# A change to a kernel

A Trainium2 kernel in raw Bass. Each change is traced through the code before it is run; then its result is given, and at the end why.

## The inputs

From the reference program:

~~~python
D_MODEL = 1024
BATCH = 1
SEQ = 256
DEPTH = 1
N_META = 16
ATTN_HEADS = 4
ATTN_HEAD_DIM = 64
ATTN_VALUE_DIM = 2 * ATTN_HEAD_DIM
ATTN_WIDTH = ATTN_HEADS * ATTN_VALUE_DIM
CONV_WIDTH = D_MODEL - ATTN_WIDTH
CONV_K = 3
MIX_WIDTH = ATTN_WIDTH + CONV_WIDTH
IN_PROJ_WIDTH = 3 * ATTN_WIDTH + 3 * CONV_WIDTH
N_EXPERTS = 16
EC_CAPACITY_FACTOR = 2
D_FF_EXPERT = 2 * D_MODEL
ROPE_THETA = 10000.0
Q_BLOCK = 128
NORM_EPS = 1e-6
N_BRANCHES = 4
BRANCH_WIDTH = 512
D_FF = 4 * D_MODEL
DN_HEADS = 4
DN_HEAD_DIM = 128
DN_CONV = 4
DN_CHUNK = 64
MLA_HEADS = 4
MLA_Q_RANK = 256
MLA_KV_RANK = 128
MLA_NOPE = 128
MLA_ROPE = 64
MLA_V = 128
MLA_QK_DIM = MLA_NOPE + MLA_ROPE
SG_GROUPS = 4
SG_GROUP_DIM = 128
SG_CHUNK = 128
FOX_HEADS = 4
FOX_HEAD_DIM = 128
D_IN = sum(IN_SPLITS)
_drawn_inputs = setup_inputs
def setup_inputs(seed=0):
    out = dict(first_inputs(seed))
    for name, value in second_inputs(seed + 1).items():
        if name != "x":
            out[name + "_2"] = value
    return out
def setup_inputs(seed=0):
    import zlib
    import numpy as np
    out = dict(_drawn_inputs(seed))
    spreads = {}
    factors = {'lambda_q1': 8.0,
     'attn_subln_g': 3.729,
     'ffn_norm_g': 3.964,
     'mla_q_norm_g_2': 6.351,
     'mla_kv_norm_g_2': 3.432,
     'mla_qk_q_g_2': 6.075,
     'mla_qk_k_g_2': 6.016,
     'fox_q_norm_g_2': 4.181,
     'fox_k_norm_g_2': 4.613,
     'dn_out_norm_g_2': 3.466,
     'sg_v_norm_g_2': 4.938,
     'sg_b_s_2': 3.411}
    for name, (base, spread) in spreads.items():
        noise = np.random.default_rng([zlib.crc32(name.encode()), seed]).standard_normal(out[name].shape)
        drawn = base * np.exp(spread * noise) if base else spread * noise
        out[name] = __import__('jax').numpy.asarray(drawn.astype(out[name].dtype))
    for name, factor in factors.items():
        out[name] = (out[name] * factor).astype(out[name].dtype)
    return out
~~~

## The kernel

This version passes the check below. Parts that the changes do not touch are left out, as marked.

~~~python
from contextlib import ExitStack
from itertools import cycle
import numpy as np
import concourse.bass as bass
from concourse import mybir
F32 = mybir.dt.float32
F32R = mybir.dt.float32r
I32 = mybir.dt.int32
ALU = mybir.AluOpType
ACT = mybir.ActivationFunctionType
AX = mybir.AxisListType.X
P = 128
# ... lines 13 to 16 left out
CAP = 34
# ... lines 18 to 95 left out
    def mark(self, name, *event, by=1):
        self.count[name] = self.count.get(name, 0) + by
        if not self.final:
            assert event not in self.value, event
        self.value[event] = (name, self.count[name])
        return self.sem(name), by
    def at(self, *event):
        if not self.final:
            return None, 0
        name, n = self.value[event]
        return self.sem(name), n
# ... lines 107 to 111 left out
    def wait_ge(self, sem, value):
        if sem is not None and self.reached.get(sem.name, 0) < value:
            self.e.wait_ge(sem, value)
            self.reached[sem.name] = value
class Rehearsal:
    def then_inc(self, sem, by):
        return self
# ... lines 119 to 123 left out
    def wait_ge(self, sem, value):
        return self
# ... lines 126 to 131 left out
        before, self.held[bank] = self.held.get(bank), tile
        self.where[tile] = bank
        return before
    def of(self, *tile):
        return self.where.get(tile, 0)
CHUNKS = (slice(0, 64), slice(64, 128))
# ... lines 138 to 142 left out
class Memory:
    def __init__(self, nc):
# ... lines 145 to 186 left out
        self.c4 = {key: small(4) for key in [(name, ti) for name in ("fq", "fk", "sg", "q", "k", "on") for ti in range(2)]}
# ... lines 188 to 193 left out
        at = [ring0]
# ... lines 195 to 202 left out
        at[0] = ring0 + 2048 * (WH_SLOT + 2)
# ... lines 204 to 217 left out
        at[0] = mix0
        self.qraw, self.t1, self.t2 = take("qraw", 2 * L, 2), take("t1", 2 * L, 2), take("t2", 2 * L, 2)
        at[0] = ar0
# ... lines 221 to 241 left out
        at[0] = ar0
# ... lines 243 to 246 left out
        at[0] = ar0 + 6272
# ... lines 248 to 258 left out
        at[0] = ring0
# ... lines 260 to 270 left out
        at[0] = raw0 + 1024 * RAW
        KW = take("KW", NK2 + NW2)
        self.KW, self.KT, self.VW = KW, KW[:, 0:NK2], KW[:, NK2:NK2 + NW2]
        at[0] = ring0 + 2048 * WP_SLOT
# ... lines 275 to 306 left out
        self.KD = KDT[:, 0:1024].rearrange("p (t h d) -> p t h d", t=2, h=4)
# ... lines 308 to 315 left out
        self.T4 = R1.rearrange("p (w h c) -> p w h c", w=4, h=4)
        self.LT, self.QK = eights(BTf[:, 0:512]), eights(BTf[:, 1024:1536])
        self.X, self.XT, self.T1, M0 = (eights(R4[:, 1024 * q:1024 * q + 512]) for q in range(4))
        self.M = [M0, eights(BTf[:, 2048:2560])]
        self.U, self.WT = eights(R4[:, 3072:4096]), eights(BTf[:, 2048:3072])
# ... lines 321 to 327 left out
        self.STs = [heads(R4[:, 1024:1536]), heads(R4[:, 0:512])]
        self.SD, self.VN = heads(R4[:, 512:1024]), heads(R4[:, 2048:2560])
        self.ON = R1[:, 2048:3072].rearrange("p (t h d) -> p t h d", t=2, h=4)
# ... lines 331 to 337 left out
        at[0] = big0
# ... lines 339 to 345 left out
        at[0] = big0 + 16384 + 4 * 256
# ... lines 347 to 350 left out
    def first_piece(self, j):
        i = j // 2
        if 8 <= j < 12:
            c = slice(1024 * (j % 2), 1024 * (j % 2) + 1024)
            return tuple(v.rearrange("p (k c) -> p k c", k=2) for v in (self.ring[i][:, c], self.wh[j % 5], self.ring_lo[i][:, c]))
        c = slice(128 * (j % 2), 128 * (j % 2) + 128)
# ... lines 357 to 361 left out
        at = (0, 2048, 2048, 0)[i] + m * 256
# ... lines 363 to 377 left out
def pe_program(pe, m, sig, banks):
    e, at, mark = pe.e, sig.at, sig.mark
    PS, ident = m.PS, m.ident
    def room(bank, *tile):
        before = banks.put(bank, *tile)
        if before is not None:
            pe.wait_ge(*at("out", *before))
        return bank
# ... lines 386 to 391 left out
    for ti, (c0, n) in enumerate(TT):
# ... lines 393 to 409 left out
        for ti in range(3):
# ... lines 411 to 420 left out
        for ti, (c0, n) in enumerate(TT):
# ... lines 422 to 424 left out
    def rotate(n):
        b = room(4 + n % 2, "rot", n)
        pe.wait_ge(*at("out", "kq", n))
        pe.wait_ge(*at("rotm"))
        e.matmul(PS[:, b, 0:L], m.rotm, m.qraw[:, n % 2, :], start=True, stop=True).then_inc(*mark("pe_proj", "in", "rot", n))
# ... lines 430 to 442 left out
        for ti, (c0, n) in enumerate(TT[:2]):
# ... lines 444 to 454 left out
    for ti in range(3):
# ... lines 456 to 465 left out
    def scores(u):
        ti, h = divmod(u, 4)
        if ti == 2:
            b = [room(2 * (u % 2) + i, "s", u, i) for i in range(2)]
            for h in range(4):
                for i in range(2):
                    rows, out = slice(64 * i, 64 * i + 64), slice(32 * h, 32 * h + 32)
# ... lines 473 to 478 left out
        for i in range(2):
# ... lines 480 to 483 left out
            rows = slice(64 * i, 64 * i + 64)
# ... lines 485 to 493 left out
        ti, h = divmod(u, 4)
# ... lines 495 to 573 left out
    def turn_rows(ti, b0, b1, halves=(0, 1)):
# ... lines 575 to 598 left out
        for ti in (0, 2):
# ... lines 600 to 627 left out
    for ti, (c0, n) in enumerate(TT):
        pe.wait_ge(*at("aff", ti))
        ins = e.transpose(PS[0:16, b, c0:c0 + n], m.af[0:n, ti, :], ident[0:n, 0:n])
# ... lines 631 to 637 left out
    for ti, (c0, n) in enumerate(TT[:2]):
        ins = e.transpose(PS[0:n, bm, ti * 16:ti * 16 + 16], m.wk[0:16, 1, c0:c0 + n], ident[0:16, 0:16])
# ... lines 640 to 642 left out
    for ti, (c0, n) in enumerate(TT[:2]):
        ins = e.transpose(PS[0:n, b, ti * 16:ti * 16 + 16], m.aT[0:16, c0:c0 + n], ident[0:16, 0:16])
# ... lines 645 to 650 left out
        for ti in range(2):
# ... lines 652 to 658 left out
    def gate_up(ex):
        r0 = CAP * ex
        for k in range(8):
# ... lines 662 to 670 left out
            for mat in range(2):
# ... lines 672 to 679 left out
                for q in range(2):
                    b = room(2 * mat + q, "gu", ex, q, mat) if k == 0 else 2 * mat + q
                    for g in range(2):
                        ins = e.matmul(PS[64 * g:64 * g + 64, b, :], m.XG[:, k, r0:r0 + 64],
                                       m.ring[s][:, (2 * g + q) * 512:(2 * g + q) * 512 + 512], start=(k == 0), stop=(k == 7))
                ins.then_inc(*mark("pe_moe", "used", slot))
    def gates(p):
        b = room(next(misc), "gt", p)
        for ti in range(2):
# ... lines 689 to 691 left out
    def scatter(p):
# ... lines 693 to 696 left out
        for i in range(4):
            ti, db = divmod(i, 2) if p == 8 else (i % 2, i // 2)
            rows = (slice(0, 128), slice(0, 64), slice(64 * db, 64 * db + 64))[max(p - 6, 0)]
            b = room((4, 5, 6, 7)[i] if p == 8 else next(misc), "sc", p, ti, db)
            e.matmul(PS[:, b, :], m.GT[rows, ti, :], m.Y[rows, db * 512:db * 512 + 512], start=True, stop=True).then_inc(*mark("pe_moe", "in", "sc", p, ti, db))
    def turn_hidden(ex):
        for q in range(2):
            b = room(next(misc), "ht", ex, q)
# ... lines 705 to 733 left out
    rot = cycle(range(6))
# ... lines 735 to 744 left out
    def tile_hT(n, *tile):
        v = [x.rearrange("p (k c) -> p k c", k=8) for x in piece(n)]
        b = room(next(rot), *tile)
# ... lines 748 to 767 left out
    def tile_sides(n, *tile):
        hi, lo = (x.rearrange("p (k c) -> p k c", k=8) for x in piece(n))
        b = room(next(ff_rot), *tile)
# ... lines 771 to 808 left out
    def turn4(srcs, after, *tile, rows=128):
        b = room(next(rot), *tile)
# ... lines 811 to 815 left out
    for ti in range(2):
        for q in range(3):
            if (ti, q) == (1, 1):
                nat(8)
            turn4([m.QT[:, 4 * q + h, ti * 128:ti * 128 + 128] for h in range(4)], [("silu", 11)], "N", ti, q).then_inc(*mark("pe_gdn", "in", "N", ti, q))
# ... lines 821 to 824 left out
    b = room(next(rot), "gc")
# ... lines 826 to 833 left out
    e.matmul(PS[:, b, 36:40], tri, m.lf[:, 1, :], start=False, stop=True).then_inc(*mark("pe_gdn", "in", "gc"))
    for q in range(2):
        b = room(next(rot), "dec", q)
        pe.wait_ge(*at("RB"))
        e.matmul(PS[:, b, 0:256], m.KT[:, K_BLK:K_BLK + 128], m.RBf[:, 256 * q:256 * q + 256], start=True, stop=True).then_inc(*mark("pe_gdn", "in", "dec", q))
    for s in range(9, 12):
        nat(s)
    for ti in range(2):
        for w, (src, name) in enumerate(((m.N[:, ti, 0:4], "qn"), (m.N[:, ti, 4:8], "kn"), (m.KB[:, ti], "kb"), (m.QD[:, ti], "qd"))):
            turned = [("out", "N", t_, q) for t_ in range(2) for q in range(3)]
            turn4([src[:, h, :] for h in range(4)], [(name, ti), *turned], "T4", ti, w).then_inc(*mark("pe_gdn", "in", "T4", ti, w))
# ... lines 845 to 847 left out
    for w, name in ((2, "LT"), (0, "QK")):
        for ti in range(2):
            b = room(next(rot), name, ti)
            for t_ in range(2):
                for w_ in range(4):
                    pe.wait_ge(*at("out", "T4", t_, w_))
            for h in range(4):
                for rows in CHUNKS:
                    block = slice(ti * 128 + rows.start, ti * 128 + rows.stop)
                    ins = e.matmul(PS[rows, b, h * 64:h * 64 + 64], m.T4[:, 1, h, block], m.T4[:, w, h, block], start=True, stop=True)
            ins.then_inc(*mark("pe_gdn", "in", name, ti))
    def turn_blocks(b, src, q):
        for r in range(4):
            for rows in CHUNKS:
# ... lines 862 to 864 left out
    for q in range(2):
        b = room(next(rot), "X0", q)
        pe.wait_ge(*at("level", 0))
        turn_blocks(b, m.M[0], q).then_inc(*mark("pe_gdn", "in", "X0", q))
    def eight(lhs, rhs, name, n, cols=64):
        for q in range(2):
            b = room(next(rot), name, n, q)
            for r in range(4):
                for rows in CHUNKS:
                    ins = e.matmul(PS[rows, b, r * cols:r * cols + cols], lhs(rows, 4 * q + r), rhs(rows, 4 * q + r), start=True, stop=True)
            ins.then_inc(*mark("pe_gdn", "in", name, n, q))
    def latent_turn(ti):
        b = room(next(rot), "ct", ti)
# ... lines 878 to 882 left out
    def sg_mix(ti):
        b = room(next(rot), "sgm", ti)
# ... lines 885 to 891 left out
    def fox_turn(ti, q):
        turn4([m.F[:, q, ti, 128 * h:128 * h + 128] for h in range(4)], [("fox normed", ti, q)], "ft", ti, q).then_inc(*mark("pe_side", "in", "ft", ti, q))
    def gate(n):
        tile_hT(P_GATE + n, "gate", n).then_inc(*mark("pe_c_proj", "in", "gate", n))
    def fill(n):
# ... lines 897 to 920 left out
        elif n == 9:
            nat(27)
            fox_turn(0, 0)
            gate(0)
            sg_turn(1)
            fox_turn(1, 0)
        else:
            gate(1)
    for n in range(1, 6):
# ... lines 930 to 934 left out
        if n > 1:
            b = [room(next(rot), "XT", n - 1, g) for g in range(2)]
            for q in range(2):
                pe.wait_ge(*at("out", "dX", n - 1, q))
                for i in range(4 * q, 4 * q + 4):
                    for g, rows in enumerate(CHUNKS):
                        ins = e.transpose(PS[0:64, b[g], i * 64:i * 64 + 64], m.X[rows, i, :], ident[rows, rows])
                        if i == 7:
                            ins.then_inc(*mark("pe_gdn", "in", "XT", n - 1, g))
        fill(2 * n)
        for q in range(2):
            pe.wait_ge(*at("out", "T1", n, q))
            if n == 1:
                pe.wait_ge(*at("XT 0"))
            else:
                for g in range(2):
                    pe.wait_ge(*at("out", "XT", n - 1, g))
        if n < 5:
            eight(lambda rows, r: m.XT[rows, r, :], lambda rows, r: m.T1[rows, r, :], "dX", n)
        else:
            eight(lambda rows, r: m.T1[rows, r, :], lambda rows, r: m.XT[rows, r, :], "dXT", n)
    gate(2)
    for q in range(2):
        pe.wait_ge(*at("out", "dXT", 5, q))
        pe.wait_ge(*at("out", "N", q, 2))
    eight(lambda rows, r: m.XT[rows, r, :], lambda rows, r: m.N[rows, r // 4, 8 + r % 4, :], "U", 0, 128)
    for ti in range(2):
        pe.wait_ge(*at("kg", ti))
    b = [room(next(rot), "W", 0, q) for q in range(2)]
    for r in range(8):
        for q, rows in enumerate(CHUNKS):
# ... lines 966 to 1007 stand in the diff
        for ti in range(2):
            for nb in range(2):
                b = room(next(rot), "mq", ti, nb)
                for t_ in range(2):
                    pe.wait_ge(*at("out", "ct", t_))
                for k in range(2):
                    ins = e.matmul(PS[:, b, 0:384], m.CT1[:, k, ti * 128:ti * 128 + 128],
                                   m.raw[(RAW_UQ + k) % RAW][:, 384 * nb:384 * nb + 384], start=(k == 0), stop=(k == 1))
                ins.then_inc(*mark("pe_side", "in", "mq", ti, nb))
    def latent_kv():
        pe.wait_ge(*at("raw", RAW_UKV))
        for ti in range(2):
            for nb in range(2):
                b = room(next(rot), "mkv", ti, nb)
                e.matmul(PS[:, b, 0:512], m.CT2[:, ti * 128:ti * 128 + 128], m.raw[RAW_UKV % RAW][:, 512 * nb:512 * nb + 512],
                         start=True, stop=True).then_inc(*mark("pe_side", "in", "mkv", ti, nb))
    def row_decay(h):
        b = room(next(rot), "rd", h)
        pe.wait_ge(*at("rows", h))
        e.matmul(PS[:, b, 0:256], one, m.R0, start=True, stop=False)
# ... lines 1028 to 1034 stand in the diff
    gate(7)
    latent_kv()
    on_turn(1)
    def score(u):
        fox, h, ti = UNITS[u]
        nk = 128 * ti + 128
        q0 = slice(ti * 128, ti * 128 + 128)
        b = room(next(rot), "sc2", u)
        if fox:
            for t_ in range(2):
                for q in range(2):
                    pe.wait_ge(*at("out", "ft", t_, q))
            ins = e.matmul(PS[:, b, 0:nk], m.FT[0][:, h, q0], m.FT[1][:, h, 0:nk], start=True, stop=True)
        else:
            for t_ in range(2):
                for name in ("q1", "q2", "k1", "k2"):
                    pe.wait_ge(*at("out", name, t_))
            e.matmul(PS[:, b, 0:nk], m.Q1[:, h, q0], m.K1[:, h, 0:nk], start=True, stop=False)
            ins = e.matmul(PS[:, b, 0:nk], m.Q2[0:64, h, q0], m.K2[0:64, h, 0:nk], start=False, stop=True)
        ins.then_inc(*mark("pe_attn2", "in", "sc2", u))
    def turn_scores(u):
        ti = UNITS[u][2]
        b = room(next(rot), "pt", u)
        pe.wait_ge(*at("probs", u))
        for kt in range(ti + 1):
            ins = e.transpose(PS[:, b, kt * 128:kt * 128 + 128], m.SCs[u % 4][:, kt * 128:kt * 128 + 128], ident)
        ins.then_inc(*mark("pe_attn2", "in", "pt", u))
    def value(u):
        fox, h, ti = UNITS[u]
        b = room(next(rot), "ov", u)
        pe.wait_ge(*at("out", "pt", u))
        if fox:
            for t_ in range(2):
                pe.wait_ge(*at("out", "nat", 6, t_))
# ... lines 1069 to 1078 left out
    for u in range(16):
# ... lines 1080 to 1084 left out
        gate(8 + u)
# ... lines 1086 to 1092 left out
    gate(24)
    value(15)
    for n in range(25, 32):
        gate(n)
    four = cycle(range(4))
    for i in range(4):
# ... lines 1099 to 1101 left out
        for mo in range(8):
            v = [x.rearrange("p (m k c) -> p m k c", m=2, k=4) for x in piece(P_BRANCH + 4 * i + mo // 2)]
            b = room(next(four), "br", i, mo)
# ... lines 1105 to 1136 left out
def act_program(act, m, sig, banks, t):
    e, at, mark, now = act.e, sig.at, sig.mark, sig.now
    PS, H = m.PS, m.H
# ... lines 1140 to 1158 left out
    def rows_hi(ti):
        c0, n = TT[ti]
        for half in range(2):
            k4 = slice(4 * half, 4 * half + 4)
# ... lines 1163 to 1174 left out
    for n in range(8):
        b = banks.of("kq", n)
        act.wait_ge(*at("in", "kq", n))
        if n > 1:
            act.wait_ge(*at("in", "rot", n - 2))
# ... lines 1180 to 1185 left out
        if n == 5:
# ... lines 1187 to 1190 left out
            act.wait_ge(*at("lambda sums"))
# ... lines 1192 to 1220 left out
    for ti in range(2):
# ... lines 1222 to 1295 left out
    for ti in (0, 2, 1):
# ... lines 1297 to 1341 left out
    def row_sums(src, c, *event):
        act.wait_ge(*now("act_sums"))
        e.activation(m.JKf, src, ACT.Square, accum_out=c).then_inc(*mark("act_sums", "sums", *event))
    for ti in range(2):
# ... lines 1346 to 1350 left out
    for ti in range(2):
# ... lines 1352 to 1379 left out
        for ti in range(2):
# ... lines 1381 to 1402 left out
    e.activation(m.spa, m.spa, ACT.Exp, scale=-1.0).then_inc(*mark("act_gdn", "sp exp"))
    act.wait_ge(*at("out", "nat", 0, 1))
    e.activation(m.beta, m.MS[:, :, 452:456], ACT.Exp, scale=-1.0).then_inc(*mark("act_gdn", "beta exp"))
    act.wait_ge(*at("kw2"))
    e.activation(m.ea, m.VW[:, W_ALOG:W_ALOG + 4], ACT.Exp).then_inc(*mark("act_gdn", "ea"))
    act.wait_ge(*at("sp one"))
    e.activation(m.spa, m.spa, ACT.Ln).then_inc(*mark("act_gdn", "sp ln"))
    nat(8)
    for ti in range(2):
        if ti == 1:
            act.wait_ge(*at("in", "N", 1, 0))
            e.copy(m.N[:, 1, 0:4, :], PS[:, banks.of("N", 1, 0), :].rearrange("p (g c) -> p g c", g=4)).then_inc(*mark("act_gdn", "out", "N", 1, 0))
        act.wait_ge(*at("in", "N", ti, 2))
        act.wait_ge(*at("beta"))
        for h in range(4):
            event = ("out", "N", ti, 2) if h == 3 else ("v part", ti, h)
            e.mul(m.N[:, ti, 8 + h, :], PS[:, banks.of("N", ti, 2), 128 * h:128 * h + 128], m.beta[:, ti, h:h + 1]).then_inc(*mark("act_gdn", *event))
    for ti in range(2):
# ... lines 1421 to 1424 left out
        e.activation(m.squares[:, ti], m.N[:, ti, 0:8, :], ACT.Square).then_inc(*mark("act_gdn", "qk squares", ti))
    act.wait_ge(*at("out", "gc"))
    e.activation(m.eg, m.GC[:, 0:8], ACT.Exp).then_inc(*mark("act_gdn", "eg"))
    act.wait_ge(*at("ed"))
    e.activation(m.ed, m.ed, ACT.Exp).then_inc(*mark("act_gdn", "ed exp"))
    e.activation(m.egl, m.GC[:, 16:32], ACT.Exp).then_inc(*mark("act_gdn", "egl"))
    def sums(parts, c, *event):
        for g, v in enumerate(parts):
            if g % 4 == 0:
                act.wait_ge(*now("act_sums"))
            said = ("sums", *event) if g == len(parts) - 1 else ("sum", g, *event)
            e.activation(m.JK[:, g % 4, 0:v.shape[1]], v, ACT.Square, accum_out=c[:, g:g + 1]).then_inc(*mark("act_sums", *said))
    hi(P_NAT + 12)
    for q in range(2):
        act.wait_ge(*at("out", "dec", q))
        e.activation(m.DT[:, 4 * q:4 * q + 4, :], m.DT[:, 4 * q:4 * q + 4, :], ACT.Exp).then_inc(*mark("act_gdn", "decay exp", q))
# ... lines 1441 to 1447 left out
    for ti in range(2):
        for w in (0, 2):
            act.wait_ge(*at("in", "T4", ti, w))
            e.copy(m.T4[:, w, :, ti * 128:ti * 128 + 128], PS[:, banks.of("T4", ti, w), :].rearrange("p (g c) -> p g c", g=4)).then_inc(*mark("act_gdn", "out", "T4", ti, w))
        nat(13 + ti)
    for ti in range(2):
        for name, dst, c in (("kg", m.KG, m.bg), ("kd", m.KD, m.ed)):
# ... lines 1455 to 1457 left out
            for h in range(4):
                event = (name, ti) if h == 3 else (name + " part", ti, h)
                e.mul(dst[:, ti, h, :], m.N[:, ti, 4 + h, :], c[:, 4 * ti + h:4 * ti + h + 1]).then_inc(*mark("act_gdn", *event))
    nat(15)
    for ti in range(2):
        act.wait_ge(*at("out", "nat", 0, ti))
        for name, a, z in (("cq", 0, 256), ("ckv", 256, 384), ("kr", 384, 448)):
            sums([m.MS[:, ti, a:z]], m.c1[name, ti], name, ti)
# ... lines 1466 to 1468 left out
    def gate(n):
        hi(P_GATE + n + 3)
        act.wait_ge(*at("in", "gate", n))
        if n < 8:
            for ti in range(2):
                act.wait_ge(*at("out", "QK", ti))
        else:
            for ti in range(2):
                act.wait_ge(*at("in", "bt", 0, ti))
        if n >= 24:
            act.wait_ge(*at("in", "rd", 3))
        if n >= 28:
            for ti in range(2):
                act.wait_ge(*at("in", "k1", ti))
        e.activation(m.gate_room(n // 8, n % 8), PS[:, banks.of("gate", n), 0:256], ACT.Tanh, scale=0.5).then_inc(*mark("act_gate", "out", "gate", n))
    def fill(n):
# ... lines 1485 to 1510 left out
        elif n == 9:
            nat(27)
            gate(0)
            sg_turn(1)
        else:
            gate(1)
    def sg_sums(ti):
        act.wait_ge(*at("out", "nat", 3, ti))
        sums([m.SV[:, ti, 128 * g:128 * g + 128] for g in range(4)], m.c4["sg", ti], "sg", ti)
    def fox_sums(ti, q):
        name = ("fq", "fk")[q]
        act.wait_ge(*at("out", "nat", 4 + q, ti))
        sums([m.F[:, q, ti, 128 * h:128 * h + 128] for h in range(4)], m.c4[name, ti], name, ti)
    for n in range(1, 6):
        fill(2 * n - 1)
        act.wait_ge(*at("in", "T1", n, 0))
        if n == 1:
            for q in range(2):
                act.wait_ge(*at("in", "X0", q))
        else:
            act.wait_ge(*at("in", "dX", n - 1, 1))
        e.copy(m.T1[:, 0:4, :], PS[:, banks.of("T1", n, 0), 0:256].rearrange("p (r c) -> p r c", r=4)).then_inc(*mark("act_gdn", "out", "T1", n, 0))
        if n > 1:
            for g, rows in enumerate(CHUNKS):
                act.wait_ge(*at("in", "XT", n - 1, g))
                e.copy(m.XT[rows, :, :], PS[0:64, banks.of("XT", n - 1, g), :].rearrange("p (r c) -> p r c", r=8)).then_inc(*mark("act_gdn", "out", "XT", n - 1, g))
        fill(2 * n)
    gate(2)
    for q in range(2):
        act.wait_ge(*at("in", "U", 0, q))
# ... lines 1541 to 1556 stand in the diff
                act.wait_ge(*at("in", "mq", ti, nb))
                src = PS[:, banks.of("mq", ti, nb), 0:384].rearrange("p (h d) -> p h d", h=2)
                for ti_ in range(2):
                    act.wait_ge(*at("out", "W", 0, ti_))
                e.copy(m.MQ[:, ti, 2 * nb:2 * nb + 2, :], src).then_inc(*mark("act_side", "out", "mq", ti, nb))
    def latent_kv():
        for ti in range(2):
            for nb in range(2):
                act.wait_ge(*at("in", "mkv", ti, nb))
# ... lines 1566 to 1572 stand in the diff
    def softmax(u):
        o = 3 * (u % 4)
        nk = 128 * UNITS[u][2] + 128
        S_ = m.SCs[u % 4][:, 0:nk]
        act.wait_ge(*at("score max", u))
        e.activation(S_, S_, ACT.Exp, bias=m.sr[:, o:o + 1], scale=1.0, accum_out=m.sr[:, o + 1:o + 2]).then_inc(*mark("act_attn2", "score exp", u))
    def turned_scores(u):
        nk = 128 * UNITS[u][2] + 128
        act.wait_ge(*at("in", "pt", u))
        if u > 3:
            act.wait_ge(*at("in", "ov", u - 4))
        e.copy(m.PTs[u % 4][:, 0:nk], PS[:, banks.of("pt", u), 0:nk]).then_inc(*mark("act_attn2", "out", "pt", u))
    def value(u):
        fox, h, ti = UNITS[u]
        act.wait_ge(*at("in", "ov", u))
        e.copy(m.BT(3 if fox else 1)[:, h, ti * 128:ti * 128 + 128], PS[:, banks.of("ov", u), 0:128]).then_inc(*mark("act_attn2", "out", "ov", u))
    def query_turn(ti):
        tsl = slice(ti * 128, ti * 128 + 128)
        act.wait_ge(*at("in", "q1", ti))
        e.mul(m.Q1[:, :, tsl], PS[:, banks.of("q1", ti), :].rearrange("p (g c) -> p g c", g=4), m.VW[:, W_QGC:W_QGC + 1]).then_inc(*mark("act_side", "out", "q1", ti))
        act.wait_ge(*at("in", "q2", ti))
        e.copy(m.Q2[0:64, :, tsl], PS[0:64, banks.of("q2", ti), :].rearrange("p (g c) -> p g c", g=4)).then_inc(*mark("act_side", "out", "q2", ti))
    def key_turn(ti):
        tsl = slice(ti * 128, ti * 128 + 128)
        act.wait_ge(*at("in", "k1", ti))
# ... lines 1598 to 1600 left out
    for u in range(16):
# ... lines 1602 to 1604 left out
        gate(8 + u)
        if u < 4:
# ... lines 1607 to 1609 left out
            if u % 2 == 0:
                sums([m.MQ[:, ti, h, :] for h in range(4)], m.c4["q", ti], "q", ti)
            else:
                sums([m.MK[:, ti, h, :] for h in range(4)], m.c4["k", ti], "k", ti)
# ... lines 1614 to 1620 left out
    gate(24)
    value(15)
    for ti in range(2):
# ... lines 1624 to 1626 left out
    for n in range(25, 32):
        gate(n)
    def branch_hi(i):
# ... lines 1630 to 1636 left out
        act.wait_ge(*(at("in", "br", 1, 7) if i == 3 else at("in", "gate", 31)))
# ... lines 1638 to 1674 left out
        for ti in range(2):
# ... lines 1676 to 1684 left out
def piece_done(n):
# ... lines 1686 to 1689 left out
    if n < P_BRANCH:
        return "in", "gate", n - P_GATE
# ... lines 1692 to 1700 left out
def dve_program(dve, m, sig, banks, t):
    e, at, mark, now = dve.e, sig.at, sig.mark, sig.now
    PS, H = m.PS, m.H
# ... lines 1704 to 1707 left out
    for ti, (c0, n) in enumerate(TT):
# ... lines 1709 to 1721 left out
    for ti, (c0, n) in enumerate(TT):
# ... lines 1723 to 1742 left out
    for ti, (c0, n) in enumerate(TT):
# ... lines 1744 to 1755 left out
    def angles():
# ... lines 1757 to 1763 left out
        e.tensor_scalar(kk, kk, TWO_PI / 4, 3.1415925, ALU.add, ALU.min).then_inc(*mark("dve_norm", "quarter on"))
        dve.wait_ge(*now("dve_norm"))
        e.tensor_scalar(kk, kk, -3.1415925, None, ALU.max).then_inc(*mark("dve_norm", "angle cos"))
    def prepared():
# ... lines 1768 to 1774 left out
        e.tensor_reduce(m.l2, lt, AX, ALU.add).then_inc(*mark("dve_norm", "lambda sums"))
# ... lines 1776 to 1783 left out
    def rotated(n):
        which, h = divmod(n, 4)
        j = n % 2
        dve.wait_ge(*at("in", "rot", n))
# ... lines 1788 to 1790 left out
        e.tensor_tensor(m.t2[:, j, :], PS[:, banks.of("rot", n), 0:L], m.sinT, ALU.mult).then_inc(*mark("dve_rope", "out", "rot", n))
# ... lines 1792 to 1815 left out
        rowm, rowl, rows, rowr = (m.st[0:n, 8 * j + 2 * q:8 * j + 2 * q + 2] for q in range(4))
# ... lines 1817 to 1865 left out
    def out_sums(ti):
# ... lines 1867 to 1869 left out
        e.tensor_reduce(ss, m.Osq[:, 0:128 * H_].rearrange("p (h d) -> p h d", h=H_), AX, ALU.add).then_inc(*mark("dve_attn", "o sums", ti))
# ... lines 1871 to 1931 left out
    def normed(ti, half):
        d = slice(512 * half, 512 * half + 512)
# ... lines 1934 to 1970 left out
    for ti in (0, 2, 1):
# ... lines 1972 to 1980 left out
    for ti in (0, 2, 1):
# ... lines 1982 to 2011 left out
        for ti in range(2):
# ... lines 2013 to 2029 left out
        for ti in range(2):
# ... lines 2031 to 2072 left out
    for ti in range(2):
        e.tensor_tensor(m.XB[:, ti, :], H[:, ti, :], m.gbc, ALU.mult).then_inc(*mark("dve_norm2", "hg", ti))
    for ti in range(2):
        x = m.fr[:, ti:ti + 1]
        dve.wait_ge(*at("sums", "h", ti))
        e.tensor_scalar(x, x, 1.0 / D, EPS, ALU.mult, ALU.add).then_inc(*mark("dve_norm2", "mean h", ti))
    lo(3)
    for ti in range(2):
        x, y, z = m.fr[:, ti:ti + 1], m.fr[:, 2 + ti:3 + ti], m.fr[:, 4 + ti:5 + ti]
        dve.wait_ge(*at("power h", ti))
        dve.wait_ge(*at("sums", "hg", ti))
# ... lines 2084 to 2086 left out
    for ti in range(2):
# ... lines 2088 to 2101 left out
    for j in range(4):
        s_ = slice(2 * j, 2 * j + 2)
# ... lines 2104 to 2127 left out
    def mean_of(c, mean, *event):
        dve.wait_ge(*at("sums", *event))
        e.tensor_scalar(c, c, mean, EPS, ALU.mult, ALU.add).then_inc(*mark("dve_side", "mean", *event))
    spx, spa, beta = m.spx, m.spa, m.beta
    for ti in range(2):
# ... lines 2133 to 2164 left out
    for q in range(2):
# ... lines 2166 to 2171 left out
        if q == 0:
            for ti in range(2):
                dve.wait_ge(*at("qk squares", ti))
                e.tensor_reduce(m.n8[ti], m.squares[:, ti], AX, ALU.add).then_inc(*mark("dve_gdn", "sums", "n8", ti))
# ... lines 2176 to 2179 left out
    def scaled(dst, src, c, W, *event):
        e.tensor_tensor(dst, src, bc(c, 2, W), ALU.mult).then_inc(*mark("dve_gdn", *event))
    for ti in range(2):
        c = m.n8[ti]
        s_ = slice(4 * ti, 4 * ti + 4)
# ... lines 2185 to 2198 left out
    for ti in range(2):
        for w in (1, 3):
            dve.wait_ge(*at("in", "T4", ti, w))
            e.tensor_copy(m.T4[:, w, :, ti * 128:ti * 128 + 128], PS[:, banks.of("T4", ti, w), :].rearrange("p (g c) -> p g c", g=4)).then_inc(*mark("dve_gdn", "out", "T4", ti, w))
# ... lines 2203 to 2206 left out
    for name, dst in (("LT", m.LT), ("QK", m.QK)):
        for ti in range(2):
# ... lines 2209 to 2211 left out
    def latent_norm(ti):
        parts = (("cq", 0, 256, 1.0 / 256), ("ckv", 256, 384, 1.0 / 128), ("kr", 384, 448, None))
        for name, a, z, mean in parts[:2]:
            v = m.MS[:, ti, a:z]
            dve.wait_ge(*at("power", name, ti))
            dve.wait_ge(*at("sums", "kr", ti))
# ... lines 2218 to 2227 left out
    def sg_norm(ti):
        c = m.c4["sg", ti]
# ... lines 2230 to 2243 left out
    def fox_norm(ti, q):
        v4 = m.F[:, q, ti, :].rearrange("p (h d) -> p h d", h=4)
        name = ("fq", "fk")[q]
        c = m.c4[name, ti]
# ... lines 2248 to 2250 left out
    def fox_turn(ti, q):
        dve.wait_ge(*at("in", "ft", ti, q))
        for ti_ in range(2):
            dve.wait_ge(*at("kg", ti_))
            dve.wait_ge(*at("kd", ti_))
        e.tensor_scalar(m.FT[q][:, :, ti * 128:ti * 128 + 128], PS[:, banks.of("ft", ti, q), :].rearrange("p (g c) -> p g c", g=4),
                        m.VW[:, W_FQ + q:W_FQ + q + 1], None, ALU.mult).then_inc(*mark("dve_side", "out", "ft", ti, q))
    def gate(n):
        lo(P_GATE + n + 3)
    def fill(n):
# ... lines 2261 to 2291 left out
        elif n == 9:
            nat(27)
            fox_turn(0, 0)
            gate(0)
            fox_turn(1, 0)
        else:
            gate(1)
# ... lines 2299 to 2307 left out
    for n in range(1, 6):
        fill(2 * n - 1)
        dve.wait_ge(*at("in", "T1", n, 1))
        if n > 1:
            dve.wait_ge(*at("in", "dX", n - 1, 1))
        e.tensor_copy(m.T1[:, 4:8, :], PS[:, banks.of("T1", n, 1), 0:256].rearrange("p (r c) -> p r c", r=4)).then_inc(*mark("dve_gdn", "out", "T1", n, 1))
        fill(2 * n)
        if n < 5:
            for q in range(2):
                v = m.X[:, 4 * q:4 * q + 4, :]
                dve.wait_ge(*at("in", "dX", n, q))
                e.tensor_tensor(v, v, PS[:, banks.of("dX", n, q), 0:256].rearrange("p (r c) -> p r c", r=4), ALU.subtract).then_inc(*mark("dve_gdn", "out", "dX", n, q))
        for q in range(2) if n == 5 else ():
            v = m.XT[:, 4 * q:4 * q + 4, :]
            dve.wait_ge(*at("in", "dXT", n, q))
            e.tensor_tensor(v, v, PS[:, banks.of("dXT", n, q), 0:256].rearrange("p (r c) -> p r c", r=4), ALU.subtract).then_inc(*mark("dve_gdn", "out", "dXT", n, q))
    gate(2)
    fox_norm(1, 1)
    for q in range(2):
        dve.wait_ge(*at("in", "W", 0, q))
        e.tensor_copy(m.WT[:, :, 64 * q:64 * q + 64], PS[:, banks.of("W", 0, q), :].rearrange("p (r c) -> p r c", r=8)).then_inc(*mark("dve_gdn", "out", "W", 0, q))
    for c in range(4):
        ti, r0 = c // 2, 64 * (c % 2)
        rows = slice(r0, r0 + 64)
        ST = m.STs[(c + 1) % 2]
# ... lines 2333 to 2343 stand in the diff
            dve.wait_ge(*at("egl"))
            dve.wait_ge(*at("out", "kv", c - 1))
            o = 8 * (c % 2) + 4 * ti
            e.tensor_tensor(m.SD, m.STs[c % 2], bc(m.egl[:, o:o + 4], 2, 128), ALU.mult).then_inc(*mark("dve_gdn", "faded", c))
# ... lines 2348 to 2356 stand in the diff
        else:
            for c in range(4):
                dve.wait_ge(*at("out", "go", c))
        e.tensor_scalar(m.R0, m.KT[:, K_TRI:K_TRI + 256], m.lf[:, 0, h:h + 1], None, ALU.mult).then_inc(*mark("dve_attn2", "rows half", h))
        e.tensor_scalar(m.RD, tri, m.lf[:, 1, h:h + 1], None, ALU.mult).then_inc(*mark("dve_attn2", "rows", h))
    def row_decay(h):
        dve.wait_ge(*at("in", "rd", h))
        for ti in range(2):
            nk = 128 * ti + 128
            event = ("out", "rd", h) if ti else ("dm half", h)
            e.scalar_tensor_tensor(m.DM[:, h % 2, ti, 0:nk], PS[:, banks.of("rd", h), 0:nk], m.GC[:, 32 + 4 * ti + h:33 + 4 * ti + h],
                                   m.MB[:, 256 - nk:256], ALU.subtract, ALU.subtract, reverse1=True).then_inc(*mark("dve_attn2", *event))
    def on_norm(ti):
        v, c = m.ON[:, ti], m.c4["on", ti]
        mean_of(c, 1.0 / 128, "on", ti)
        dve.wait_ge(*at("power", "on", ti))
        dve.wait_ge(*at("out", "nat", 1, ti))
        for h in range(4):
            event = ("on", ti) if h == 3 else ("on part", ti, h)
            e.scalar_tensor_tensor(v[:, h, :], v[:, h, :], c[:, h:h + 1], m.Z[:, ti, 128 * h:128 * h + 128], ALU.mult, ALU.mult).then_inc(*mark("dve_gdn", *event))
    def on_turned(ti):
        dve.wait_ge(*at("in", "bt", 0, ti))
        e.tensor_scalar(m.BT(0)[:, :, ti * 128:ti * 128 + 128], PS[:, banks.of("bt", 0, ti), :].rearrange("p (g c) -> p g c", g=4),
# ... lines 2380 to 2386 stand in the diff
    row_decay(0)
    gate(7)
    on_turned(1)
    def softmax(u):
        fox, h, ti = UNITS[u]
        nk = 128 * ti + 128
        S_, o = m.SCs[u % 4][:, 0:nk], 3 * (u % 4)
        bias, scale = (m.DM[:, h % 2, ti, 0:nk], 128.0 ** -0.5) if fox else (m.MB[:, 256 - nk:256], m.c4["q", ti][:, h:h + 1])
        dve.wait_ge(*at("in", "sc2", u))
        dve.wait_ge(*at("out", "rd", h))
        if not fox:
            dve.wait_ge(*at("q scale", ti))
        if u > 3:
            dve.wait_ge(*at("in", "pt", u - 4))
        e.scalar_tensor_tensor(S_, PS[:, banks.of("sc2", u), 0:nk], scale, bias, ALU.mult, ALU.add).then_inc(*mark("dve_attn2", "out", "sc2", u))
        dve.wait_ge(*now("dve_attn2"))
        e.tensor_reduce(m.sr[:, o:o + 1], S_, AX, ALU.max, negate=True).then_inc(*mark("dve_attn2", "score max", u))
        dve.wait_ge(*at("score exp", u))
        e.reciprocal(m.sr[:, o + 2:o + 3], m.sr[:, o + 1:o + 2]).then_inc(*mark("dve_attn2", "score inverse", u))
        dve.wait_ge(*now("dve_attn2"))
        e.tensor_scalar(S_, S_, m.sr[:, o + 2:o + 3], None, ALU.mult).then_inc(*mark("dve_attn2", "probs", u))
    def query_power(ti):
        mean_of(m.c4["q", ti], 1.0 / 192, "q", ti)
    def query_norm(ti):
        dve.wait_ge(*at("power", "q", ti))
        e.tensor_scalar(m.c4["q", ti], m.c4["q", ti], 192.0 ** -0.5, None, ALU.mult).then_inc(*mark("dve_side", "q scale", ti))
    def key_power(ti):
        c = m.c4["k", ti]
        dve.wait_ge(*at("sums", "k", ti))
        e.tensor_scalar(c, c, m.c1["kr", ti], None, ALU.add).then_inc(*mark("dve_side", "k sums", ti))
        dve.wait_ge(*now("dve_side"))
        e.tensor_scalar(c, c, 1.0 / 192, EPS, ALU.mult, ALU.add).then_inc(*mark("dve_side", "mean", "k", ti))
    def key_norm(ti):
        c = m.c4["k", ti]
# ... lines 2421 to 2424 left out
    for u in range(16):
# ... lines 2426 to 2428 left out
        gate(8 + u)
# ... lines 2430 to 2445 left out
    for n in range(24, 28):
        gate(n)
# ... lines 2448 to 2455 left out
    for n in range(28, 32):
        gate(n)
# ... lines 2458 to 2462 left out
    for i in range(4):
        for mo in range(8):
# ... lines 2465 to 2467 left out
            dve.wait_ge(*at("out", "gate", 8 * i + mo))
# ... lines 2469 to 2486 left out
        for ti in range(2):
# ... lines 2488 to 2501 left out
    for i in range(32):
# ... lines 2503 to 2510 left out
        if i in (8, 10):
            r = m.fr[:, 4 + i // 2:5 + i // 2]
            dve.wait_ge(*at("sums", "h2", i // 2 - 4))
# ... lines 2514 to 2520 left out
        for ti in range(2):
# ... lines 2522 to 2525 left out
def pool_program(pool, m, sig, banks, t):
    e, at, mark, now = pool.e, sig.at, sig.mark, sig.now
    mhalf, KT, VW = m.mhalf, m.KT, m.VW
    pool.wait_ge(*at("mhalf"))
    for ti, (c0, n) in enumerate(TT):
# ... lines 2531 to 2543 left out
    for ti, (c0, n) in enumerate(TT):
        pool.wait_ge(*at("out", "o", ti))
        if ti > 0:
            pool.wait_ge(*at("o sums", ti - 1))
# ... lines 2548 to 2554 left out
    for ti in (2, 0, 1):
# ... lines 2556 to 2570 left out
        for ti in range(2):
# ... lines 2572 to 2591 left out
    for ti in range(2):
        power(m.n8[ti], 8, "n8", ti)
    def turned(out, x, table, w, *event):
        x1, x2 = x[..., 0:32], x[..., 32:64]
        for i, (a, t_) in enumerate(zip((x1, x2, x2, x1), table)):
            pool.wait_ge(*now("pool_side"))
            e.tensor_tensor(w[i], a, t_, ALU.mult).then_inc(*mark("pool_side", "turned part", i, *event))
# ... lines 2599 to 2601 left out
    for ti in range(2):
# ... lines 2603 to 2608 left out
    for ti in range(2):
# ... lines 2610 to 2612 left out
    for n in range(1, 6):
# ... lines 2614 to 2624 left out
        elif n == 2:
            for ti in range(2):
                power(m.c4["sg", ti], 4, "sg", ti)
        elif n == 3:
            power(m.c4["fq", 0], 4, "fq", 0)
        elif n == 4:
            power(m.c4["fq", 1], 4, "fq", 1)
        else:
            power(m.c4["fk", 0], 4, "fk", 0)
    power(m.c4["fk", 1], 4, "fk", 1)
    for ti in range(2):
        power(m.c4["on", ti], 4, "on", ti)
    def queries_turned(ti):
        x = m.MQ[:, ti, :, 128:192]
        pool.wait_ge(*at("sums", "q", ti))
        pool.wait_ge(*at("in", "mkv", 1, 1))
        turned(x, x, [bc(m.rope_q[:, i, ti, :], 1, 4) for i in range(4)], m.rope_w, "q rotated", ti)
    for ti in range(2):
        power(m.c4["q", ti], 4, "q", ti)
        queries_turned(ti)
        power(m.c4["k", ti], 4, "k", ti)
# ... lines 2646 to 2652 left out
def sp_program(sp, m, sig, banks, t):
    e, at, mark = sp.e, sig.at, sig.mark
# ... lines 2655 to 2668 left out
    def freed(i):
# ... lines 2670 to 2682 left out
        if s < 17:
            return [("in", "o", 2), ("out", "conv", 11), ("o sums", 2)]
# ... lines 2685 to 2735 left out
def program(nc, t):
    ctx = ExitStack()
    with ctx:
        m = Memory(nc)
        m.PS = ctx.enter_context(nc.psum_tensor("PS", [P, 8, 512], F32))
        sig = Signals(lambda name: ctx.enter_context(nc.semaphore(name)))
        banks = Banks()
# ... lines 2743 to 2749 left out
        block = ctx.enter_context(nc.Block())
        @block.sync
        def _(e):
            sp_program(Lane(e), m, sig, banks, t)
        @block.scalar
        def _(e):
            act_program(Lane(e), m, sig, banks, t)
        @block.vector
        def _(e):
            dve_program(Lane(e), m, sig, banks, t)
        @block.gpsimd
        def _(e):
            pool_program(Lane(e), m, sig, banks, t)
        @block.tensor
# ... lines 2764 to 2818 left out
    rows = lambda w: w.reshape(-1, 128, 1024)
# ... lines 2820 to 2857 left out
~~~

## The check

Each version is built for the chip and then run in the instruction-level simulator with its race detector on. The run must end, and the outputs must be finite and agree with the reference within bounds. A version can fail by a data race, a semaphore race, a deadlock, NaN or inf, wrong values, a read of memory that it has not written, or a refusal by the build. The simulator fills memory that was never written with NaN and refuses most reads of bytes that still belong to an earlier tile.

## Change 1, to the kernel above

~~~diff
--- before.py
+++ after.py
@@ -966,42 +966,57 @@
             ins = e.matmul(PS[:, b[q], r * 64:r * 64 + 64], m.KG[rows, r // 4, r % 4, :], m.XT[rows, r, :], start=True, stop=True)
             if r == 7:
                 ins.then_inc(*mark("pe_gdn", "in", "W", 0, q))
-    for c in range(4):
-        ti, r0 = c // 2, 64 * (c % 2)
-        rows, other = CHUNKS[c % 2], CHUNKS[1 - c % 2]
-        values_of = (lambda h: m.VN[rows, h, :]) if c > 0 else (lambda h: m.U[rows, h, :])
-        if c > 0:
-            ST = m.STs[c % 2]
-            b = room(next(rot), "ws", c)
-            pe.wait_ge(*at("out", "kv", c - 1))
-            for q in range(2):
-                pe.wait_ge(*at("out", "W", 0, q))
-            b_o = room(next(rot), "go", c)
-            for h in range(4):
-                ins = e.matmul(PS[rows, b, h * 128:h * 128 + 128], m.WT[:, 4 * ti + h, r0:r0 + 64], ST[:, h, :], start=True, stop=True)
-                if h == 3:
-                    ins.then_inc(*mark("pe_gdn", "in", "ws", c))
-                e.matmul(PS[other, b_o, h * 128:h * 128 + 128], m.T4[:, 3, h, ti * 128 + r0:ti * 128 + r0 + 64], ST[:, h, :],
-                         start=(h == 0), stop=False)
-            gate(2 + c)
-        else:
-            b_o = room(next(rot), "go", c)
+    go_bank = [0] * 4
+    def values_of(c, h):
+        return (m.VN if c > 0 else m.U)[CHUNKS[c % 2], h, :]
+    def with_state(c):
+        ti, block = c // 2, CHUNKS[c % 2]
+        rows, other, tokens = block, CHUNKS[1 - c % 2], slice(c * 64, c * 64 + 64)
+        ST = m.STs[c % 2]
+        b = room(next(rot), "ws", c)
+        pe.wait_ge(*at("out", "kv", c - 1))
+        for q in range(2):
+            pe.wait_ge(*at("out", "W", 0, q))
+        go_bank[c] = room(next(rot), "go", c)
+        for h in range(4):
+            ins = e.matmul(PS[rows, b, h * 128:h * 128 + 128], m.WT[:, 4 * ti + h, block], ST[:, h, :], start=True, stop=True)
+            if h == 3:
+                ins.then_inc(*mark("pe_gdn", "in", "ws", c))
+            e.matmul(PS[other, go_bank[c], h * 128:h * 128 + 128], m.T4[:, 3, h, tokens], ST[:, h, :], start=(h == 0), stop=False)
+    def state(c):
         pe.wait_ge(*(at("out", "ws", c) if c > 0 else at("out", "U", 0, 0)))
-        if c < 3:
-            b_s = room(next(rot), "kv", c)
-            for t_ in range(2):
-                pe.wait_ge(*at("kd", t_))
-            for h in range(4):
-                ins = e.matmul(PS[:, b_s, h * 128:h * 128 + 128], m.KD[rows, ti, h, :], values_of(h), start=True, stop=True)
-            ins.then_inc(*mark("pe_gdn", "in", "kv", c))
+        b = room(next(rot), "kv", c)
+        for t_ in range(2):
+            pe.wait_ge(*at("kd", t_))
+        for h in range(4):
+            ins = e.matmul(PS[:, b, h * 128:h * 128 + 128], m.KD[CHUNKS[c % 2], c // 2, h, :], values_of(c, h), start=True, stop=True)
+        ins.then_inc(*mark("pe_gdn", "in", "kv", c))
+    def with_values(ti):
         for t_ in range(2):
             pe.wait_ge(*at("out", "QK", t_))
+        pe.wait_ge(*at("out", "ws", 2 * ti + 1))
+        if ti == 0:
+            go_bank[0] = room(next(rot), "go", 0)
         for h in range(4):
-            ins = e.matmul(PS[other, b_o, h * 128:h * 128 + 128], m.QK[rows, 4 * ti + h, :], values_of(h),
-                           start=(c == 0), stop=(c == 0 or h == 3))
-        ins.then_inc(*mark("pe_gdn", "in", "go", c))
-        if c in (1, 2):
-            fox_turn(c - 1, 1)
+            for c in (2 * ti, 2 * ti + 1):
+                ins = e.matmul(PS[CHUNKS[1 - c % 2], go_bank[c], h * 128:h * 128 + 128], m.QK[CHUNKS[c % 2], 4 * ti + h, :], values_of(c, h),
+                               start=(c == 0), stop=(c == 0 or h == 3))
+                if h == 3:
+                    ins.then_inc(*mark("pe_gdn", "in", "go", c))
+    state(0)
+    gate(3)
+    with_state(1)
+    gate(4)
+    state(1)
+    with_values(0)
+    with_state(2)
+    gate(5)
+    state(2)
+    fox_turn(0, 1)
+    fox_turn(1, 1)
+    with_state(3)
+    gate(6)
+    with_values(1)
     def latent_q():
         for k in range(2):
             pe.wait_ge(*at("raw", RAW_UQ + k))
@@ -1028,7 +1043,6 @@
         e.matmul(PS[:, b, 128:256], one, m.RD, start=False, stop=True).then_inc(*mark("pe_attn2", "in", "rd", h))
     def on_turn(ti):
         turn4([m.ON[:, ti, h, :] for h in range(4)], [("on", ti)], "bt", 0, ti).then_inc(*mark("pe_attn2", "in", "bt", 0, ti))
-    gate(6)
     latent_q()
     on_turn(0)
     row_decay(0)
@@ -1541,16 +1555,15 @@
         for q_ in range(2):
             act.wait_ge(*at("out", "dXT", 5, q_))
         e.copy(m.U[:, 4 * q:4 * q + 4, :], PS[:, banks.of("U", 0, q), :].rearrange("p (r c) -> p r c", r=4)).then_inc(*mark("act_gdn", "out", "U", 0, q))
-    for c in range(4):
-        rows, other = CHUNKS[c % 2], CHUNKS[1 - c % 2]
-        if c > 0:
-            gate(2 + c)
-        act.wait_ge(*at("in", "go", c))
-        e.copy(m.ON[rows, c // 2, :, :], PS[other, banks.of("go", c), :].rearrange("p (h d) -> p h d", h=4)).then_inc(*mark("act_gdn", "out", "go", c))
-        if c % 2 == 1:
-            for c_ in (c - 1, c):
-                act.wait_ge(*at("out", "go", c_))
-            sums([m.ON[:, c // 2, h, :] for h in range(4)], m.c4["on", c // 2], "on", c // 2)
+    for ti in range(2):
+        gate(3 + 2 * ti)
+        gate(4 + 2 * ti)
+        for c in (2 * ti, 2 * ti + 1):
+            act.wait_ge(*at("in", "go", c))
+            e.copy(m.ON[CHUNKS[c % 2], ti, :, :], PS[CHUNKS[1 - c % 2], banks.of("go", c), :].rearrange("p (h d) -> p h d", h=4)).then_inc(*mark("act_gdn", "out", "go", c))
+        for c in (2 * ti, 2 * ti + 1):
+            act.wait_ge(*at("out", "go", c))
+        sums([m.ON[:, ti, h, :] for h in range(4)], m.c4["on", ti], "on", ti)
     def latent_q():
         for ti in range(2):
             for nb in range(2):
@@ -1566,7 +1579,6 @@
                 src = PS[:, banks.of("mkv", ti, nb), :].rearrange("p (h d) -> p h d", h=2)
                 e.copy(m.MK[:, ti, 2 * nb:2 * nb + 2, :], src[:, :, 0:128]).then_inc(*mark("act_side", "mk", ti, nb))
                 e.copy(m.MV[:, ti, 2 * nb:2 * nb + 2, :], src[:, :, 128:256]).then_inc(*mark("act_side", "out", "mkv", ti, nb))
-    gate(6)
     latent_q()
     gate(7)
     latent_kv()
@@ -2333,11 +2345,13 @@
         if c == 0:
             dve.wait_ge(*at("in", "kv", 0))
             e.tensor_copy(ST, PS[:, banks.of("kv", 0), :].rearrange("p (h d) -> p h d", h=4)).then_inc(*mark("dve_gdn", "out", "kv", 0))
+            gate(3)
             continue
         dve.wait_ge(*at("in", "ws", c))
         for q in range(2):
             dve.wait_ge(*at("out", "U", 0, q))
-        dve.wait_ge(*at("in", "go", c - 1))
+        if c > 1:
+            dve.wait_ge(*at("in", "go", c - 2))
         e.tensor_tensor(m.VN[rows], m.U[rows, 4 * ti:4 * ti + 4, :], PS[rows, banks.of("ws", c), :].rearrange("p (h d) -> p h d", h=4),
                         ALU.subtract).then_inc(*mark("dve_gdn", "out", "ws", c))
         if c < 3:
@@ -2348,9 +2362,10 @@
             dve.wait_ge(*now("dve_gdn"))
             dve.wait_ge(*at("in", "kv", c))
             e.tensor_tensor(ST, m.SD, PS[:, banks.of("kv", c), :].rearrange("p (h d) -> p h d", h=4), ALU.add).then_inc(*mark("dve_gdn", "out", "kv", c))
-        gate(2 + c)
-        if c < 3:
-            fox_turn(c - 1, 1)
+        gate(3 + c)
+        if c == 2:
+            fox_turn(0, 1)
+            fox_turn(1, 1)
     def row_start(h):
         if h > 0:
             dve.wait_ge(*at("in", "rd", h - 1))
@@ -2380,7 +2395,6 @@
                         m.VW[:, W_OUTG:W_OUTG + 1], None, ALU.mult).then_inc(*mark("dve_gdn", "out", "bt", 0, ti))
     on_norm(0)
     row_start(0)
-    gate(6)
     on_turned(0)
     on_norm(1)
     dve.wait_ge(*now("dve_gdn"))
~~~

### Trace

1. Hunks in order.
 - PE, first hunk: the four-chunk loop becomes `with_state`, `state`, `with_values`. It touches PSUM tiles `ws`, `kv`, `go`, semaphore `pe_gdn`, buffers VN, U, STs, KD, QK, T4, WT. `go_bank` carries a bank between calls. `gate(3..6)` and `fox_turn(0,1)`, `fox_turn(1,1)` are re-placed.
 - PE, second hunk: the later `gate(6)` is removed.
 - ACT, first hunk: two gates, then two `go` copies, then `sums`, for each `ti`.
 - ACT, second hunk: the later `gate(6)` is removed.
 - DVE, first hunk: `gate(3)` follows the `kv` 0 copy. The wait on `("in","go",c-1)` becomes `c-2`, for c > 1 only.
 - DVE, second hunk: `gate(3 + c)`, and both fox turns after c = 2.
 - DVE, third hunk: the later `gate(6)` is removed.

2. Indices on PE. `tokens = slice(c * 64, c * 64 + 64)`: c=1 gives 64:128, c=2 gives 128:192, c=3 gives 192:256, equal to `ti*128+r0`. `block` is 0:64 or 64:128, equal to `r0:r0+64`. `values_of(0,h)` is `m.U[0:64,h,:]`, and c=1 gives `m.VN[64:128,h,:]`. The operands match the removed lines.

3. Accumulation of a `go` tile. For c=1, `with_state(1)` writes `PS[0:64, go_bank[1]]` with `start=(h == 0)`, and `with_values(0)` adds with `start=False` and stop at h=3. The Trainium skill's PSUM page says that `first_mm` clears bits over the bank and the written quadrants. Does another start hit that bank in between? Between them come gate 4, `kv` 1 and `go` 0, which take other banks if the rotation separates them, so the banks must be counted. For c=0 each h has `start=True` on its own 128 columns and nothing accumulates later, so the clears are harmless.

4. The rotation. `rot = cycle(range(6))`, and each of `room(next(rot), ...)`, `tile_hT` (gates) and `turn4` (fox turns) advances it once. Let `kv` 0 have relative position 0, with banks counted modulo 6:
 - `state(0)`: kv0, 0.
 - gate 3: 1.
 - `with_state(1)`: ws1, 2; go1, 3.
 - gate 4: 4.
 - `state(1)`: kv1, 5.
 - `with_values(0)`: go0, position 6, bank 0.
 - `with_state(2)`: ws2, 7, bank 1; go2, 8, bank 2.
 - gate 5: 9, bank 3.
 - `state(2)`: kv2, 10, bank 4.
 - fox_turn(0,1): 11, bank 5.
 - fox_turn(1,1): 12, bank 0.
 - `with_state(3)`: ws3, 13, bank 1; go3, 14, bank 2.
 - gate 6: 15, bank 3.
 Go1's bank 3 is not reused before gate 5, which follows `with_values(0)`, so step 3 holds for c=1.

5. First half, walked for waits. go0 takes kv0's bank and waits on `("out","kv",0)`, which DVE marks after `("in","kv",0)`; that was issued first, so it is met. ws2 waits on gate 3's output, which ACT issues first of all in this part. go2 waits on `("out","ws",1)`, marked by DVE from ws1; DVE no longer waits on go 0 there. gate 5 waits on `("out","go",1)`. ACT runs gates 3 and 4, then go 0 and go 1, both signalled by `with_values(0)`, already issued. `with_values(0)` itself waits on `("out","ws",1)`, which is available. No cycle so far.

6. Second half: go2 sits at position 8 and go3 at position 14. The difference is exactly 6, so both fall on bank 2. What does `room` do for go3? `before = banks.put(bank, *tile)` returns `("go", 2)`, the tile still held there, and `pe.wait_ge(*at("out", *before))` makes PE wait on `("out","go",2)`. Who marks it? ACT, with `mark("act_gdn", "out", "go", c)` at c=2, after `act.wait_ge(*at("in", "go", c))`. Who marks `("in","go",2)`? Only `with_values(1)`, at `ins.then_inc(*mark("pe_gdn", "in", "go", c))` with h == 3. That call stands after `with_state(3)` and `gate(6)` on the same PE stream.

7. Can the wait be skipped or met another way? `Lane.wait_ge` skips only where `reached` already has the value, and PE has earlier waited only on smaller `act_gdn` counts, since out-go-2 comes late in ACT's stream. All earlier `act_gdn` increments together stay below the count that this copy supplies. ACT is meanwhile at ti=1: gate 5 passes, and then `gate(6)` waits on `("in","gate",6)`, which PE issues after go3. ACT is therefore stuck before its go copy as well. The cycle is: PE at room(go3), needing the ACT copy of go2, needing PE's gate 6 and `with_values(1)`, both behind room(go3).

8. Could hidden lines shift the count? The tail of `tile_hT` and `turn4`, and `piece`, are partly left out. The visible openings take one bank each, and every consumer reads one bank per gate or turn (`banks.of("gate", n)`, `banks.of("ft", ti, q)`), which supports one advance apiece. In the removed order, each go tile received its `in` mark before the next go tile was roomed, so such a wait could never turn on itself.

9. DVE hazards, briefly. VN at c=2 writes partitions 0:64, which the chunk 1 readers do not touch; c=3 writes 64:128 and waits on `("in","go",1)`. That mark comes from the same PE stream after the kv1 reads. The skill's TensorE page says that matmuls complete in program order, so this closes. At c=1 no earlier VN reader exists, since chunk 0 reads U.

10. State buffers. `kv` 2 overwrites STs[1], whose readers ws1 and the state part of go1 precede `("in","kv",2)` in PE order. `kv` 1 writes STs[0], which shares R4[1024:1536] with XT; XT's last readers, U and W, precede `("in","ws",1)`. Both close.

11. ACT copies and DVE turns. The copy of go 0 may run while PE finishes go 1, but those are banks 0 and 3, so they do not collide. The DVE fox turns follow `kv` 2 in the same order as PE. Gates 3 to 6 each appear once per engine, and gate 7 stays later. Nothing here fails before the stall.

12. Weighing. The only fault found is the bank wait for go3 on go2's evacuation. It is independent of timing and certain if each gate and turn takes one bank. No race or wrong value precedes it on the printed lines. The forecast is that PE stops at `room(next(rot), "go", 3)`, with ACT held at gate 6 and DVE waiting on ws 3: a deadlock.

Verdict before the run: it deadlocks (chance of passing: 4 in 100).

### Result

The version deadlocked.

~~~text
DeadlockException: Deadlock detected!
simulate(): machine quiescent with 47 timeline(s) still parked — deadlock:
  core 0 I-1814: parked on SemWait { wait: SyncWait { sync_type: semaphore, id: 106, ant_name: Some("pe_c_proj"), wait_mode: sem_ge_imm, wait_value: Some(54), wait_reg: None }, receive_overhead_ns: 8 }
  core 0 I-3695: parked on SemWait { wait: SyncWait { sync_type: semaphore, id: 107, ant_name: Some("pe_gdn"), wait_mode: sem_ge_imm, wait_value: Some(63), wait_reg: None }, receive_overhead_ns: 7 }
  core 0 I-4686: parked on SemWait { wait: SyncWait { sync_type: semaphore, id: 151, ant_name: Some("dve_side"), wait_mode: sem_ge_imm, wait_value: Some(47), wait_reg: None }, receive_overhead_ns: 8 }
[cut]
~~~

## Trying a fix

Steps 6 and 7 found it: `go` 2 and `go` 3 are six rooms apart. The parked waits on `pe_c_proj` 54 and `pe_gdn` 63 are likely ACT at gate 6 and DVE at `ws` 3; the `dve_side` 47 wait is likely Pool's. The message is cut before PE's line.

~~~diff
--- before.py
+++ after.py
@@ -1013,9 +1013,9 @@
     gate(5)
     state(2)
-    fox_turn(0, 1)
-    fox_turn(1, 1)
     with_state(3)
     gate(6)
     with_values(1)
+    fox_turn(0, 1)
+    fox_turn(1, 1)
     def latent_q():
         for k in range(2):
@@ -2364,5 +2364,5 @@
             e.tensor_tensor(ST, m.SD, PS[:, banks.of("kv", c), :].rearrange("p (h d) -> p h d", h=4), ALU.add).then_inc(*mark("dve_gdn", "out", "kv", c))
         gate(3 + c)
-        if c == 2:
+        if c == 3:
             fox_turn(0, 1)
             fox_turn(1, 1)
~~~

After `go` 2 at position 8, gate 5, `kv` 2, `ws` 3, `go` 3 and gate 6 take 9 to 13, so `with_values(1)` is issued before bank 2 returns at 14. DVE must turn after `ws` 3, hence its `c == 3`; the total of rooms is unchanged. The risk is a left-out reuse of the fox source or destination that relied on the earlier turns; the turns still precede `latent_q`, so this seems small. Chance of passing: 87 in 100.

The patched version passed the check.

The pass confirms that the new order ends with right values; the patched version was not run on a chip. It cures the fault, since go 2's last matmuls are issued before bank 2 returns. It gives up the place of the two fox turns between `state(2)` and `with_state(3)`, as PE's work while DVE forms the state that `with_state(3)` waits for, `("out", "kv", 2)`. The two hunks were tested only together, and reading `pe_c_proj` 54 as gate 6's wait and `dve_side` 47 as Pool's rests on left-out lines.

## Why change 1 failed

The rule is the code's own `room`: a queue may take a bank again only if all of its own work that the old tile's `out` mark depends on, directly or through another engine's waits, stands before that call on the queue. The removed loop gave each `go` tile its closing matmuls before a later chunk took rooms, which protected it. A chip would hang too (not run), since the Trainium skill's page "Debugging Trainium Hangs" names unsatisfiable semaphore waits as a cause.

The trace in hindsight. The forecast was right, and by the right cause. Steps 4 and 6 decided it, with ACT's earlier stop in step 7, and they hold. Step 8 leaned on partly left-out bodies of `tile_hT` and `turn4` for one advance each; the deadlock and the pass support that count but do not print it. The trace named no second fault, and the patched version keeps the DVE waits and the state order that steps 9 and 10 closed.

To carry over. When a reordering keeps a tile open across more allocations from a rotating bank cycle, count every `next` from its allocation to the last work on that queue that its evacuation waits for, here both `with_values(1)` and gate 6, and check that no allocation in that span returns to its bank.
